# A change to a kernel

A Trainium2 kernel in raw Bass. Each change is traced through the code before it is run; then its result is given, and at the end why.

## The inputs

From the reference program:

~~~python
D_MODEL = 1024
BATCH = 1
SEQ = 1024
DEPTH = 1
HEAD_DIM = 64
SWA_HEADS = 8
SWA_KV_HEADS = 2
SWA_WINDOW = 128
DSA_HEADS = 8
DSA_KV_RANK = 128
IDX_HEADS = 8
IDX_DIM = 64
IDX_TOPK_MAX = 256
DSA_QBLOCK = 128
REL_BUCKETS = 32
REL_MAX_DIST = 128
N_SELF_HEADS = SWA_HEADS + DSA_HEADS
MEM_LEN = 256
MEM_HEADS = 4
MEM_HEAD_DIM = D_MODEL // MEM_HEADS
D_FF = 4 * D_MODEL
DN_ALPHA = (2.0 * DEPTH) ** 0.25
DN_BETA = (8.0 * DEPTH) ** -0.25
LN_EPS = 1e-5
NEG_INF = -1e30
IN_SPLITS = (SWA_HEADS * HEAD_DIM,
             SWA_KV_HEADS * HEAD_DIM,
             SWA_KV_HEADS * HEAD_DIM,
             DSA_HEADS * HEAD_DIM,
             DSA_KV_RANK,
             IDX_HEADS * IDX_DIM,
             IDX_DIM,
             IDX_HEADS)
D_IN = sum(IN_SPLITS)
MIX_WIDTH = (SWA_HEADS + DSA_HEADS) * HEAD_DIM
GRID_W = 64
CTX_LEN = 256
N_MIXERS = 2
M_HEADS = 4
M_DV = D_MODEL // M_HEADS
M_DK = M_DV // 2
M_CHUNK = 128
F_GROUPS = 8
F_GROUP_DIM = D_MODEL // F_GROUPS
def setup_inputs(seed=0):
    out = dict(first_inputs(seed))
    for name, value in second_inputs(seed + 1).items():
        if name != "x":
            out[name + "_2"] = value
    return out
def setup_inputs(seed=0):
    import zlib
    import numpy as np
    out = dict(_drawn_inputs(seed))
    spreads = {}
    factors = {'b_in': 4.199,
     'swa_sinks': 22.079,
     'dsa_kv_norm_g': 6.282,
     'idx_k_ln_g': 5.163,
     'idx_k_ln_b': 8.0,
     'b_o': 2.748,
     'xa_bq': 52.223,
     'xa_bkv': 4.273,
     'xa_bo': 2.711,
     'b_up': 3.939,
     'b_down': 2.961,
     'ffn_conv_b_2': 7.803}
    for name, (base, spread) in spreads.items():
        noise = np.random.default_rng([zlib.crc32(name.encode()), seed]).standard_normal(out[name].shape)
        drawn = base * np.exp(spread * noise) if base else spread * noise
        out[name] = __import__('jax').numpy.asarray(drawn.astype(out[name].dtype))
    for name, factor in factors.items():
        out[name] = (out[name] * factor).astype(out[name].dtype)
    return out
~~~

## The kernel

This version passes the check below. Parts that the changes do not touch are left out, as marked.

~~~python
from contextlib import ExitStack
import numpy as np
import concourse.bass as bass
from concourse import mybir
F32 = mybir.dt.float32
F32R = mybir.dt.float32r
BF16 = mybir.dt.bfloat16
I32 = mybir.dt.int32
ALU = mybir.AluOpType
ACT = mybir.ActivationFunctionType
AX = mybir.AxisListType
P = 128
D = 1024
T = 1024
NT = T // P
# ... lines 16 to 18 left out
NH = 8
# ... lines 20 to 66 left out
PLACES = ("first", "out", "query0", "banded", "ix0", "ix1", "turned", "ada", "query1")
# ... lines 68 to 70 left out
def pick_rounds(n, i):
    g = NH * n + i + NH
    if g < len(FIRST_ROUNDS):
        a = sum(FIRST_ROUNDS[:g])
        return FIRST, a, a + (FIRST_ROUNDS[g] + 1) // 2, a + FIRST_ROUNDS[g]
    m, r = (n + 2, 0) if i == NH - 1 else (n + 1, 4 * i + 4)
    return (m, max(r - 1, 0), r + 1, r + 3 if r + 4 < BITS else BITS) if picking(m) else None
# ... lines 78 to 80 left out
for _slot in A_SLOTS:
    if pick_rounds(*_slot):
        for _job in sign_rounds(*[pick_rounds(*_slot)[j] for j in (0, 1, 3)]):
            UC[_job] = len(UC)
def shared_jobs(n, i):
# ... lines 86 to 98 left out
    if k > FIRST and picking(k):
        jobs["ix0"] = ("ix", k, h, 0)
# ... lines 101 to 127 left out
def build_program(nc, I, out):
    with ExitStack() as ctx:
# ... lines 130 to 213 left out
        den = view(ROWf, 2152, (NH,))
        sd = view(ROWf, 2160, (NH,))
        es = view(ROWf, 2168, (NH,))
# ... lines 217 to 312 left out
        def s(name):
            if name not in S:
                S[name] = sem(name)
            return S[name]
# ... lines 317 to 429 left out
        def _(sp):
# ... lines 431 to 445 left out
            def load_up(g, c, raw, done):
                for half in range(2):
                    sp.dma_start(raw.rearrange("p (k n) -> p k n", k=KC)[:, :, P * half:P * half + P],
                                 w_u[:, bass.ds(g * BW + (P * c + FF2 * half), P)].rearrange("(k p) n -> p k n", p=P)).then_inc(done, 16)
# ... lines 450 to 459 left out
            def mods_out(n):
                job = ("ada", 3 * n + 2)
                sp.wait_ge(u_free[U_BANK[job]], U_AT[job] + 1)
# ... lines 463 to 575 left out
        def _(pe):
# ... lines 577 to 620 left out
            every = slice(None)
# ... lines 622 to 624 left out
            def product_t(n0, b0, x_hi, x_lo, ready=None):
                for j in range(4):
                    w = split_weights(b0 + j)
                    for t in range(NT):
                        if j == 0 and ready:
                            ready(t)
                        product(bank_t(n0 + 8 * j + t)[:, 0:HALF], [(pair(x_hi, x_lo, every, k, slice(t * P, t * P + P)),
# ... lines 632 to 649 left out
            def column_tile(n, b, c, h):
                w = [cut(v[b % 2], b) for v in (WHI, WLO)]
                product(bank(n)[:, 0:BW], [(pair(*w, every, k, slice(c * P, c * P + P)), (XH0[h][:, k, :], XL0[h][:, k, :]))
# ... lines 653 to 677 left out
            for q, (k0, k1) in enumerate(MI_K):
                split_weights(MI0 + q)
                w = [cut(v[(MI0 + q) % 2], MI0 + q) for v in (WHI, WLO)]
                for t in range(NT):
                    n, at = mi_tile(t), slice(t % 4 * P, t % 4 * P + P)
# ... lines 683 to 708 left out
            for h in range(NH):
                hp = slice(DH * (h % 2), DH * (h % 2) + DH)
# ... lines 711 to 719 left out
            def shared(job):
                b, at = U_BANK[job], U_AT[job]
# ... lines 722 to 730 left out
            def freed(job):
                pe.wait_ge(u_free[U_BANK[job]], U_AT[job] + 1)
            def window_logits(m, e):
                o, c0 = shared(("a_log", m, e)), ORDER[m]
                lo, q = max(c0 - 1, 0), slice(c0 * P, c0 * P + P)
                width, r = (c0 + 1 - lo) * P, e % 2
                hp = slice(DH * r, DH * r + DH)
# ... lines 738 to 758 left out
            def index_dots(k, h, c):
                o, hp, b = shared(("ix", k, h, c)), slice(DH * (h % 2), DH * (h % 2) + DH), ORDER[k]
# ... lines 761 to 770 left out
            def latent_query(n, r):
                o, q, hp = shared(("query", n, r)), slice(ORDER[n] * P, ORDER[n] * P + P), slice(DH * r, DH * r + DH)
# ... lines 773 to 822 left out
            for n, i in A_SLOTS:
                g, jobs = NH * n + i, shared_jobs(n, i)
                def job(place):
                    if place in jobs:
                        kinds[jobs[place][0]](*jobs[place][1:])
                if 0 <= g + 1 < NH * NT:
                    sparse_logits(g + 1)
                for place in ("first", "out", "query0", "banded"):
                    job(place)
                if 0 <= g - 1 < NH * NT:
                    sparse_transposes(g - 1)
                job("ix0")
                if 0 <= g - 2 < NH * NT:
                    sparse_values(g - 2)
                for place in ("ix1", "turned", "ada", "query1"):
                    job(place)
# ... lines 839 to 855 left out
            for j in range(2):
                for j2 in (2 * j, 2 * j + 1):
                    w = split_weights(XQ0 + j2)
                    for f in range(2):
                        for h in range(2):
                            o = bank(FT["xq"] + 4 * j2 + 2 * f + h)
                            product(o, [(pair(*w, every, k, slice(f * P, f * P + P)),
# ... lines 863 to 903 left out
            def up1(g):
                for j in range(2):
                    pe.wait_ge(s("w_lo"), g * 4 + (F1 + 1 + j))
                    for f in range(2):
                        for h in range(2):
                            n = FT["up"] + 4 * j + 2 * f + h
                            pe.wait_ge(f_free, g * 8 + (n - 3))
                            product(PS[:, n % 4, :], [(pair(*W_UP[j], every, k, slice(f * P, f * P + P)),
                                                       pair(X_HI, X_LO1, every, k, slice(h * BW, h * BW + BW))) for k in range(KC)]
                                    ).then_inc(f_ready, 1)
            def down1(g, j, t, n):
                pe.wait_ge(t_free, g * 16 + (n - 3))
                product(PS[:, 4 + n % 4, :], [(pair(H_HI, H_LO, every, k, slice(t * P, t * P + P)),
# ... lines 917 to 1040 left out
            for n in range(8):
# ... lines 1042 to 1044 left out
                product(bank(FT["mq"] + n)[:, 0:BW],
                        [(pair(*w, every, k, slice(f * P, f * P + P)), (XM_HI[h][:, k, :], XM_LO[:, k, h * BW:h * BW + BW]))
# ... lines 1047 to 1070 left out
            for h in range(MH):
                for half in range(2):
                    pe.wait_ge(t_free, TT["mk"] + 4)
                    pe.wait_ge(f_free, FT["mkf"] + 4)
                    o = bank(FT["kT"] + 2 * h + half)
                    for j in range(4):
                        m = pe.transpose(o[:, j * P:j * P + P], KK[:, 4 * half + j, h * P:h * P + P], ident[:, :])
# ... lines 1078 to 1096 left out
            def up2_tile(o, part, h, buf):
                return product(o, [(pair(*W_UP[buf], every, k, slice(part * P, part * P + P)),
# ... lines 1099 to 1123 left out
            def terms2(t, ks, c0, buf):
                return [(pair(H_HI, H_LO, every, hidden_slot(c0 + k), slice(t * P, t * P + P)),
# ... lines 1126 to 1161 left out
        def _(act):
            own = [0]
            def mark(ins):
                ins.then_inc(own_act, 1)
                own[0] += 1
            def settled():
                act.wait_ge(own_act, own[0])
# ... lines 1169 to 1224 left out
            def column_out(n, name, dst, f, h):
                empty(n, dst[:, f, BW * h:BW * h + BW], bias=cols[:, COLS[name][0] + f:COLS[name][0] + f + 1])
            for f in range(3):
                column_out(FT["qa1"] + f, "qa", Q[:, 0:4, :], f, 0)
            for i in range(KC, 2 * KC):
                x0_high(i)
            act.activation(cx[:, :, :].rearrange("p k c -> p (k c)"), cols[:, COLS["c"][0]:COLS["c"][1]],
                           ACT.Silu).then_inc(s("cx_ready"), 1)
            act.wait_ge(s("ln_done"), NT)
            attn_in = s("attn_in")
            act.dma_start(mrow[:, 0:P], I["b_in"][0, 640:768].partition_broadcast(P)).then_inc(s("misc_in"), 16)
            act.dma_start(mrow[:, P:2 * P], I["b_in"][0, 1280:1408].partition_broadcast(P)).then_inc(s("misc_in"), 16)
            act.dma_start(mrow[:, 2 * P:MISC], I["b_in"][0, 1920:1992].partition_broadcast(P)).then_inc(s("misc_in"), 16)
            act.dma_start(kvg, I["dsa_kv_norm_g"][0].partition_broadcast(P)).then_inc(s("misc_in"), 16)
            act.dma_start(ikg[:, 0, :], I["idx_k_ln_g"][0].partition_broadcast(P)).then_inc(s("misc_in"), 16)
            act.dma_start(ikg[:, 1, :], I["idx_k_ln_b"][0].partition_broadcast(P)).then_inc(s("misc_in"), 16)
            act.dma_start(wuk, I["dsa_w_uk"][0].rearrange("h c d -> c h d")).then_inc(s("wuk_in"), 16)
            act.dma_start(wuv, I["dsa_w_uv"][0].rearrange("h c d -> c h d")).then_inc(attn_in, 16)
            act.dma_start(sink, I["swa_sinks"][0].partition_broadcast(P)).then_inc(attn_in, 16)
            for i, (f, h) in enumerate(QA_LAST):
                column_out(FT["qa2"] + i, "qa", Q[:, 0:4, :], f, h)
                if i == 3:
                    split_block(2)
            for f in range(4):
                for h in range(2):
                    column_out(FT["iq"] + 2 * f + h, "iq", iqT, f, h)
                    if (f, h) in ((0, 1), (2, 1)):
                        split_block(3 + f // 2)
            for h in range(2):
                a, z = BW * h, BW * h + BW
                empty(FT["ka"] + h, kaS[:, h, :], bias=cols[:, COLS["ka"][0]:COLS["ka"][1]])
                act.wait_ge(f_free, FT["ka"] + h + 1)
                for kv in range(2):
                    for r in range(2):
                        mark(act.activation(kaT[DH * r:DH * r + DH, kv, a:z], kaS[DH * kv:DH * kv + DH, h, :], ACT.Copy))
                if h == 0:
                    split_block(MI0)
            empty(FT["ukT"], wukT.rearrange("p a b -> p (a b)"))
            split_block(MI0 + 1)
            split_block(MI0 + 2)
            act.wait_ge(s("qb_in"), 16)
            act.wait_ge(s("mi_half"), 2)
            act.activation(WHI[QB0 % 2][:, :], QB_RAW, ACT.Copy).then_inc(s("w_hi"), 1)
            split_block(QB0 + 1)
            root(1, 16)
            act.wait_ge(f_ready, FT["qb1"] + 4)
            for f in range(4):
                column_out(FT["qb1"] + f, "qb", Q[:, 4:8, :], f, 1)
            act.wait_ge(s("vb_out"), 32)
            bt = bias_d.tensor
            for g in range(2):
                for h4 in range(2):
                    act.dma_start(bias[:, g * NH + 4 * h4:g * NH + 4 * h4 + 4, :],
                                  bass.AP(bt, (g * NH + 4 * h4) * P * N_BIAS + P - 1,
                                          [[N_BIAS - 1, P], [P * N_BIAS, 4], [1, 2 * P]])).then_inc(attn_in, 16)
            act.dma_start(far, bass.AP(bt, NH * P * N_BIAS, [[0, P], [P * N_BIAS, NH]]), allow_slow_non_contiguous=True).then_inc(attn_in, 16)
            for f in range(2):
                column_out(FT["qb0a"] + f, "qb", Q[:, 4:8, :], f, 0)
            for i, dst in ((0, cT), (2, ikT)):
                for h in range(2):
# ... lines 1285 to 1297 stand in the diff
                o = PS[:, U_BANK[job], :]
                if kind == "a_t":
                    m, b = job[1:]
                    if ORDER[m] == 0:
                        ins = act.activation(PS_T[:, b % 2, 1:4:2, :], o.rearrange("p (a b c) -> p a b c", a=2, b=2)[:, :, 1, :], ACT.Copy)
                    else:
                        ins = act.activation(PS_T[:, b % 2, :, :].rearrange("p a b -> p (a b)"), o, ACT.Copy)
                elif kind == "a_out":
                    m, b = ORDER[job[1]], job[2]
                    ins = act.activation(Q[:, b, m * P:m * P + P], o[:, 0:P], ACT.Copy)
                elif kind == "query":
                    n, r = job[1:]
                    ins = act.activation(QL[:, r:NH:2, :], o.rearrange("p (a b) -> p a b", a=4), ACT.Copy, scale=DH ** -0.5)
                elif kind == "d_out":
                    n = ORDER[job[1]]
                    ins = act.activation(Q[:, 4:8, n * P:n * P + P], o.rearrange("p (a b) -> p a b", a=4), ACT.Copy)
                elif kind == "ix":
                    k, h, c = job[1:]
                    a, z = BW * c, min((ORDER[k] + 1) * P, BW * c + BW)
                    i = NH * (k - FIRST) + h
                    if i >= 2:
                        act.wait_ge(s("ix_s"), i - 1)
                    ins = act.activation(RL[:, h % 2, a:z], o[:, 0:z - a], ACT.Relu, scale=DH ** -0.5)
                else:
                    n, part = job[1] // 3, job[1] % 3
                    if n >= 2 and part == 0:
                        act.wait_ge(s(f"mods_out{n % 2}"), 64 * (n // 2))
                    ins = act.activation(modr[:, n % 2, part, :], o[:, 0:ADA_Q], ACT.Copy)
                ins.then_inc(u_free[U_BANK[job]], 1)
            def count_signs(m, first, last):
                for job in sign_rounds(m, first, last):
                    w = (ORDER[m] + 1) * P
                    act.wait_ge(s("pk_limit"), UC[job] + 1)
                    act.activation(order[:, 0:w], score[:, m % 2, 0:w], ACT.Sign, bias=limit, scale=-1.0,
                                   accum_out=signs).then_inc(s("pk_count"), 1)
            L = (ORDER[FIRST] + 1) * P
            for h in range(NH):
                act.wait_ge(s("ix0_l"), h + 1)
                if h >= 2:
                    act.wait_ge(s("ix_s"), h - 1)
                act.activation(RL[:, h % 2, 0:L], PSf[:, 1024 * (h % 2):1024 * (h % 2) + L], ACT.Relu,
                               scale=DH ** -0.5).then_inc(s("ix0_e"), 1)
            for n, i in A_SLOTS:
                g, jobs = NH * n + i, shared_jobs(n, i)
                def job(place):
                    if place in jobs and jobs[place][0] != "a_log":
                        empty_shared(jobs[place])
                if 0 <= g - 1 < NH * NT:
                    h, L = (g - 1) % NH, (ORDER[(g - 1) // NH] + 1) * P
                    act.wait_ge(s("d_r"), g)
                    act.activation(LG[:, h % 2, 0:L], LG[:, h % 2, 0:L], ACT.Copy, scale=dend[:, h:h + 1]).then_inc(s("d_n"), 1)
                rounds = pick_rounds(n, i)
                for place in ("first", "out", "query0"):
                    job(place)
                if rounds:
                    count_signs(rounds[0], rounds[1], rounds[2])
                if 0 <= g < NH * NT:
                    L = (ORDER[n] + 1) * P
                    act.wait_ge(s("d_m"), g + 1)
                    if g >= 2:
                        act.wait_ge(s("d_t"), g - 1)
                    act.activation(LG[:, g % 2, 0:L], PSf[:, 1024 * (g % 2):1024 * (g % 2) + L], ACT.Exp, bias=nmd[:, i:i + 1],
                                   accum_out=dend[:, i:i + 1]).then_inc(s("d_e"), 1)
                if 0 <= g - 1 < NH * NT:
                    h, L = (g - 1) % NH, (ORDER[(g - 1) // NH] + 1) * P
                    act.wait_ge(s("d_t"), g)
                    if g >= 3:
# ... lines 1365 to 1373 stand in the diff
                    if n2 >= 1:
                        act.wait_ge(u_ready, UJ[("d_out", n2 - 1)] + 1)
# ... lines 1376 to 1383 stand in the diff
                if (n, i) == (NT - 1, 4):
                    split_block(WO0)
            for b in U_COUNT:
                act.wait_ge(u_free[b], U_COUNT[b])
            act.wait_ge(s("resid"), NT)
            for t in range(NT):
                act.activation(Q_HI[:, :, t * P:t * P + P], Q[:, :, t * P:t * P + P], ACT.Copy).then_inc(s("q_hi"), 1)
            split_block(WO0 + 1)
            for j in range(2):
                act.wait_ge(s(f"mods_out{j}"), 64 * 4)
            load_rows((0, I["ln1_g"][0]), (1, I["ln1_b"][0]))
            split_block(WO0 + 2)
            split_block(WO0 + 3)
            def memory_columns(t):
                if t == 5:
                    for k in range(0, KC, 2):
                        empty(FT["memT"] + k // 2, memT[:, k:k + 2, :].rearrange("p a b -> p (a b)"))
            layer_norm(1, memory_columns)
            for f in range(KC):
                empty(FT["xk"] + f, xkT[:, f, :], bias=cols[:, COLS["xk"][0] + f:COLS["xk"][0] + f + 1], width=MEM)
            split_block(XQ0)
            empty_high("xt1", "x1_hi")
            split_block(XQ0 + 1)
            load_rows((0, I["ln2_g"][0]), (1, I["ln2_b"][0]), (2, I["xa_bo"][0]))
            for f in range(KC):
                for h in range(2):
                    empty(FT["xq"] + 2 * f + h, Q[:, f, BW * h:BW * h + BW], bias=cols[:, COLS["xq"][0] + f:COLS["xq"][0] + f + 1])
                    if 2 * f + h in (5, 9, 13):
                        split_block(XQ0 + 2 + (2 * f + h - 5) // 4)
            for i in range(NT + 1):
                if i >= 1:
                    t = i - 1
                    act.wait_ge(s("x_t"), t + 1)
                    act.activation(XPT[:, t % 2, :], PSf[:, 2048 + 1024 * (t % 2):3072 + 1024 * (t % 2)], ACT.Copy).then_inc(s("x_te"), 1)
                if i < NT:
                    act.wait_ge(s("x_m"), i + 1)
                    for h in range(XH):
                        ins = act.activation(XP[:, i % 2, h * MEM:h * MEM + MEM],
                                             PSf[:, 1024 * (i % 2) + h * MEM:1024 * (i % 2) + h * MEM + MEM], ACT.Exp,
                                             bias=xn[:, i % 2, h:h + 1], scale=XD ** -0.5, accum_out=xd[:, i % 2, h:h + 1])
                    ins.then_inc(s("x_p"), 1)
            split_block(XO0 + 1)
            root(2, 2)
            split_block(XO0 + 2)
            split_block(XO0 + 3)
            layer_norm(2)
            empty_high("xt2", "x_hi")
            load_rows((0, I["ln3_g"][0]), (1, I["ln3_b"][0]), (2, I["b_down"][0]))
            with act.Fori(0, N_UP) as g:
                def rectify(m):
                    act.wait_ge(s("hidden1"), g * 8 + (m + 1))
                    act.wait_ge(f_ready, g * 8 + (FT["up"] + m + 1))
                    act.activation(RU[:, m % 4, :], PS[:, (FT["up"] + m) % 4, :], ACT.Relu,
                                   bias=upb[:, m // 4, (m % 4) // 2:(m % 4) // 2 + 1]).then_inc(f_free, 1)
                split(0, g * 48 + loaded(UP0))
                for m in (0, 1):
                    rectify(m)
                split(1, g * 48 + loaded(UP0 + 1))
                for m in (2, 3, 4, 5):
# ... lines 1443 to 1465 left out
            def gate_inputs(name, halves, width):
                act.wait_ge(s("gw_in"), 128)
                for h in range(halves):
                    n, at = FT[name] + h, slice(h * width, h * width + width)
# ... lines 1470 to 1474 left out
            def gates(i, w):
                act.wait_ge(s("g_a"), i + 1)
                mark(act.activation(enm[0:GR, 0:w], bb[0:GR, 0:w], ACT.Exp))
                settled()
                act.activation(enm[0:GR, 0:w], enm[0:GR, 0:w], ACT.Ln, bias=1.0).then_inc(s("g_l"), 1)
            def gates_exp(i, w):
                act.wait_ge(s("g_b"), i + 1)
                mark(act.activation(enm[0:GR, 0:w], tmp[0:GR, 0:w], ACT.Exp, scale=-1.0))
                act.activation(wsr[0:GR, 0:w], lf[0:GR, 0:w], ACT.Exp).then_inc(s("g_e"), 1)
            def weights_ctx(i):
# ... lines 1485 to 1488 left out
                for h in range(MH):
                    ins = act.activation(WIc[:, i % 2, h * P:h * P + P], PS[:, 4, h * P:h * P + P], ACT.Exp,
                                         bias=MPB[:, d * MH + h, c:c + 1], scale=-1.0)
                ins.then_inc(s("m_w"), 1)
            def scan():
                for j, (c, d) in enumerate(X_STEPS):
# ... lines 1495 to 1499 left out
                    for h in range(MH):
                        ins = act.activation(WI[:, i % 2, h * P:h * P + P], PS[:, 0, h * P:h * P + P], ACT.Exp,
# ... lines 1502 to 1504 left out
                    for h in range(MH):
                        ins = act.activation(DD[:, j % 2, h * P:h * P + P], DD[:, j % 2, h * P:h * P + P], ACT.Exp,
# ... lines 1507 to 1512 left out
                    if j >= 2:
                        act.activation(warm, ident[:, 0:1], ACT.Exp)
# ... lines 1515 to 1550 left out
            for h in range(MH):
                for half in range(2):
                    empty(FT["kT"] + 2 * h + half, kT[:, h, BW * half:BW * half + BW])
# ... lines 1554 to 1645 left out
        def _(dve):
            own = [0]
            def mark(ins):
                ins.then_inc(own_dve, 1)
                own[0] += 1
            def settled():
                dve.wait_ge(own_dve, own[0])
# ... lines 1653 to 1661 left out
            def rstd(n, r):
                dve.wait_ge(s("ln_sd"), r)
                mark(dve.reciprocal(rs[:, 0:n], sdv[:, 0:n]))
# ... lines 1665 to 1678 left out
            def tile_rstd(i, t, c=0):
                u = NT * c + t
                dve.wait_ge(s(f"st_s{c}"), NT * i + t + 1)
                mark(dve.reciprocal(rs[:, u:u + 1], sdv[:, u:u + 1]))
# ... lines 1683 to 1764 left out
                settled()
                if b > 0:
                    limit_set(i, dve.scalar_tensor_tensor(limit_i, limit_i, 1 << (b - 1), over_i, ALU.bitwise_xor, ALU.bitwise_xor))
                else:
                    mark(dve.tensor_tensor(limit_i, limit_i, over_i, ALU.bitwise_xor))
            def pick_next(w, v):
                settled()
                mark(dve.scalar_tensor_tensor(over, limit, STEP_UP, limit, ALU.mult, ALU.add))
                settled()
                mark(dve.tensor_scalar(above[:, 0:w], v, over, None, ALU.is_ge, ALU.add, accum_out=cnt))
                settled()
                mark(dve.tensor_scalar(edge, cnt, need, STEP_UP, ALU.is_ge, ALU.mult))
                settled()
                mark(dve.scalar_tensor_tensor(limit, limit, edge, limit, ALU.mult, ALU.add))
            def pick_mask(m, w, v):
                mark(dve.tensor_tensor(edge, limit, side, ALU.mult))
                mark(dve.tensor_scalar(equal[:, 0:w], v, limit, None, ALU.is_equal))
                settled()
                mark(dve.tensor_scalar(above[:, 0:w], v, side, edge, ALU.mult, ALU.is_le))
                settled()
                mark(dve.tensor_scalar(order[:, 0:w], above[:, 0:w], -2.0, float(2 * (w - TOPK)), ALU.mult, ALU.add, accum_out=begun))
                settled()
                mark(dve.tensor_tensor_scan(order[:, 0:w], equal[:, 0:w], equal[:, 0:w], begun, ALU.add, ALU.add))
                settled()
                mark(dve.scalar_tensor_tensor(equal[:, 0:w], order[:, 0:w], 0.0, equal[:, 0:w], ALU.is_le, ALU.mult))
                settled()
                if m >= FIRST + 2:
                    dve.wait_ge(s("d_l"), NH * (m - 1))
                dve.tensor_tensor(MSK[:, m % 2, 0:w], above[:, 0:w], equal[:, 0:w], ALU.subtract).then_inc(s("picked"), 1)
            def pick(m, first, last):
                w = (ORDER[m] + 1) * P
                v = score[:, m % 2, 0:w]
                for i in range(first, last):
                    if i == 0:
                        dve.wait_ge(s("ix_c"), m - FIRST + 1)
                    settled()
                    if i == 0:
                        pick_side(m, w, v)
                    else:
                        pick_bit(m, i, w, v)
                    if i == BITS - 1:
                        pick_next(w, v)
                        settled()
                        pick_mask(m, w, v)
            def window_scores(m, e):
                w0, h0 = P if ORDER[m] == 0 else 0, 4 * (e // 2) + e % 2
                dve.wait_ge(u_ready, UJ[("a_log", m, e)] + 1)
                b = U_BANK[("a_log", m, e)]
                v = PS[:, b, :].rearrange("p (a b) -> p a b", a=2)
                dve.scalar_tensor_tensor(SB[:, h0:h0 + 3:2, w0:], v[:, :, w0:], DH ** -0.5,
                                         bias[:, h0:h0 + 3:2, w0:], ALU.mult, ALU.add).then_inc(u_free[b], 1)
            def window_max(m):
                w0 = P if ORDER[m] == 0 else 0
                for e in range(4):
                    job = ("a_log", m, e)
                    dve.wait_ge(u_free[U_BANK[job]], U_AT[job] + 1)
                mark(dve.tensor_reduce(mx, SB[:, :, w0:], AX.X, ALU.max))
                settled()
                mark(dve.tensor_tensor(mx, mx, sink, ALU.max))
# ... lines 1824 to 1834 stand in the diff
                if k == FIRST:
                    dve.wait_ge(s("ix0_e"), h + 1)
                else:
                    for c in range((L - 1) // BW + 1):
                        job = ("ix", k, h, c)
                        dve.wait_ge(u_free[U_BANK[job]], U_AT[job] + 1)
                if h == 0:
                    dve.tensor_scalar(score[:, k % 2, 0:L], RL[:, 0, 0:L], iwt[:, b, 0:1], None, ALU.mult).then_inc(s("ix_s"), 1)
                else:
                    dve.wait_ge(s("ix_s"), i)
                    dve.scalar_tensor_tensor(score[:, k % 2, 0:L], RL[:, h % 2, 0:L], iwt[:, b, h:h + 1], score[:, k % 2, 0:L],
                                             ALU.mult, ALU.add).then_inc(s("ix_s"), 1)
            for h in range(NH):
                index_sum(FIRST, h)
            dve.wait_ge(s("attn_in"), 16 * 7)
            mark(dve.tensor_tensor(bias[:, NH:2 * NH, :], bias[:, NH:2 * NH, :], over_last(far, 2 * P), ALU.subtract))
            settled()
            for n, i in A_SLOTS:
                g, m = NH * n + i, n + 1
                if 0 <= g < NH * NT:
                    b = ORDER[n]
                    L = (b + 1) * P
                    dve.wait_ge(s("d_l"), g + 1)
                    near = slice(max(b - 1, 0) * P, L)
                    pair = PSf[:, 1024 * (g % 2):1024 * (g % 2) + L]
                    dve.tensor_tensor(pair[:, near], pair[:, near], bias[:, NH + i, (P if b == 0 else 0):], ALU.add).then_inc(s("d_lb"), 1)
# ... lines 1861 to 1882 stand in the diff
                        dve.wait_ge(rows_in, 32 + 16)
                    dve.scalar_tensor_tensor(XR[:, t, :], XR[:, t, :], ALPHA, out_row, ALU.mult, ALU.add).then_inc(s("resid"), 1)
            for t in range(NT):
                v = (slice(None), slice(None), slice(t * P, t * P + P))
                dve.wait_ge(s("q_hi"), t + 1)
                dve.tensor_tensor(Q_LO[v], Q[v], Q_HI[v], ALU.subtract).then_inc(s("q_lo"), 1)
            def x_low(name, sem_, dst, scale=None):
                for h in range(2):
                    v = slice(BW * h, BW * h + BW)
                    for k in range(KC):
                        n = FT[name] + KC * h + k
                        dve.wait_ge(s(sem_), KC * h + k + 1)
                        if scale is None:
                            dve.tensor_tensor(dst[k][:, v], PS[:, n % 4, :], X_HI[:, k, v], ALU.subtract).then_inc(f_free, 1)
                        else:
                            dve.scalar_tensor_tensor(dst[k][:, v], PS[:, n % 4, :], scale(k), X_HI[:, k, v], ALU.mult,
                                                     ALU.subtract).then_inc(f_free, 1)
            def residual(i, name=None):
                dve.wait_ge(rows_in, 32 + 48 * (i + 1))
                for t in range(NT):
                    if name and t % 4 == 0:
                        dve.wait_ge(f_ready, FT[name] + 2 * t + 8)
                    dve.scalar_tensor_tensor(XR[:, t, :], XR[:, t, :], ALPHA, ROW[:, 2, :], ALU.mult,
                                             ALU.add).then_inc(s("resid"), 1)
            def add_tile(name, i, j, t):
                n = TT[name] + 8 * j + t
                dve.wait_ge(s("resid"), NT * i + t + 1)
                dve.wait_ge(t_ready, n + 1)
                v = XR[:, t, HALF * j:HALF * j + HALF]
                ins = dve.tensor_tensor(v, v, PS[:, 4 + n % 4, 0:HALF], ALU.add)
                ins.then_inc(t_free, 1)
                if j == 3:
                    dve.wait_ge(t_free, n + 1)
            dve.wait_ge(rows_in, 32 + 48)
            for j in range(3):
                for t in range(NT):
                    add_tile("wo", 0, j, t)
            layer_norm(1, lambda t: add_tile("wo", 0, 3, t))
            dve.wait_ge(s("mem_in"), 32)
            for j in range(2):
                for t in range(2):
                    n = TT["xv"] + 2 * j + t
                    dve.wait_ge(t_ready, n + 1)
                    dve.tensor_tensor(xv[:, t, BW * j:BW * j + BW], PS[:, 4 + n % 4, :], vrow[:, BW * j:BW * j + BW],
                                      ALU.add).then_inc(t_free, 1)
            x_low("xt1", "x1_hi", X_LO0)
            residual(1, "xt1")
            for i in range(NT + 2):
                if i < NT:
                    dve.wait_ge(s("x_s"), i + 1)
                    mark(dve.tensor_reduce(xm[:, i % 2, :], PSf[:, 1024 * (i % 2):1024 * (i % 2) + 1024]
                                           .rearrange("p (a b) -> p a b", a=XH), AX.X, ALU.max))
                    settled()
                    dve.tensor_scalar(xn[:, i % 2, :], xm[:, i % 2, :], -XD ** -0.5, None, ALU.mult).then_inc(s("x_m"), 1)
                if i >= 2:
                    t = i - 2
                    dve.wait_ge(s("x_o"), t + 1)
                    v = PSf[:, 2048 + 1024 * (t % 2):3072 + 1024 * (t % 2)].rearrange("p (a b) -> p a b", a=8)
                    q = (slice(None), slice(None), slice(t * P, t * P + P))
# ... lines 1942 to 1944 left out
                if i < NT:
                    dve.wait_ge(s("x_p"), i + 1)
                    mark(dve.reciprocal(xd[:, i % 2, :], xd[:, i % 2, :]))
# ... lines 1948 to 1985 left out
            def split_hidden(g):
                for m in range(8):
                    dve.wait_ge(s("squared"), g * 8 + (m + 1))
                    at = (slice(None), m // 2, slice(BW * (m % 2), BW * (m % 2) + BW))
# ... lines 1990 to 2026 left out
            g = slice(0, GR)
# ... lines 2028 to 2049 left out
            def gates_max(steps, MM, first, last):
                for k in range(first, last, 2):
# ... lines 2052 to 2055 left out
                    for e, (c, d) in enumerate(steps[k:k + 2]):
# ... lines 2057 to 2062 left out
                        r = slice(32 * d, 32 * d + 4)
                        mark(dve.tensor_tensor(to, bb[r, last:last + 1], MM[r, last:last + 1], ALU.add))
                    settled()
            def gates_end(w, MM):
                mark(dve.tensor_tensor(tmp[g, 0:w], bb[g, 0:w], MM[g, 0:w], ALU.add))
                for d in range(2):
                    r = slice(32 * d, 32 * d + 4)
# ... lines 2070 to 2089 left out
            def scan():
                for j, (c, d) in enumerate(X_STEPS):
# ... lines 2092 to 2116 left out
                    mark(dve.reciprocal(dn0, dn1))
# ... lines 2118 to 2154 left out
            def head_stats(k):
# ... lines 2156 to 2163 left out
                u = slice(MH * t, MH * t + MH)
# ... lines 2165 to 2167 left out
            def head_rstd(k):
                u = slice(MH * O_TILES[k], MH * O_TILES[k] + MH)
                dve.wait_ge(s("o_sd"), k + 1)
                mark(dve.reciprocal(rs[:, u], sdv[:, u]))
# ... lines 2172 to 2245 left out
            def copy_out(j, t):
                n, at = TT["mout"] + 8 * j + t, slice(HALF * j, HALF * j + HALF)
# ... lines 2248 to 2259 left out
            def new_rstd(t):
                dve.wait_ge(s("x_sd"), t + 1)
                dve.reciprocal(rs[:, NT + t:NT + t + 1], sdv[:, NT + t:NT + t + 1]).then_inc(s("x_rs"), 1)
# ... lines 2263 to 2336 left out
                    if c < 6:
                        split_hidden2(g, c)
                for j in range(2):
                    for t in range(NT):
                        add_down2(g, TT["down2"] + 16 + 8 * j + t, t, j)
                split_hidden2(g, 6)
            for c in range(3, 6):
                convolve2(N_G, c)
                split_hidden2(N_G, c)
            gate_row(128)
            base = TT["down2"] + 16 * (N_G + 1)
            for t in range(NT + 1):
                if t < NT:
                    for i in LAST_ADDS[t]:
                        add_down2(0, base + i, *LAST_TILES[i])
                    dve.wait_ge(t_free, base + LAST_ADDS[t][-1] + 1)
                    tile_stats(t, Q[:, t, :], RMS_EPS, True)
                if t >= 1:
                    branch_scale(5, t - 1)
        @block.gpsimd
        def _(pool):
            pool.memset(relb[0:NB + 1, :], 1.0).then_inc(s("relb_one"), 1)
            pool.memset(ident[:, :], 0.0).then_inc(s("pool_c"), 1)
            pool.wait_ge(s("pool_c"), 1)
            pool.affine_select(out=ident[:, :], in_=ident[:, :], compare_op=ALU.not_equal, fill=1.0, base=0,
                               pattern=[[-1, P]], channel_multiplier=1).then_inc(s("ident_ok"), 1)
            def low(buf, at, width=4 * BW):
                pool.wait_ge(s("w_hi"), at)
                pool.tensor_tensor(WLO[buf][:, 0:width], WRAW[buf][:, 0:width], WHI[buf][:, 0:width], ALU.subtract).then_inc(s("w_lo"), 1)
            def low_block(b):
                low(b % 2, split_count(b), width_of(b))
            def offset(i, beside=None):
                pool.wait_ge(rows_in, 32 + 48 * i)
                for t in range(NT):
                    if i < 3:
                        pool.wait_ge(s("ln_half"), NT * i + min(t + 2, NT))
                    pool.wait_ge(s("ln_scaled"), NT * i + t + 1)
                    pool.tensor_tensor(XR[:, t, :], XR[:, t, :], ROW[:, 1, :], ALU.add).then_inc(s("ln_done"), 1)
                    if beside:
                        beside(t)
            def first_low(t):
                if t in (3, 5):
                    a = P * (t // 4)
                    raw, hi, lo = (cut(v, 0)[:, :, a:a + P] for v in (WRAW[0], WHI[0], WLO[0]))
                    pool.wait_ge(s("w_hi"), 1)
                    pool.tensor_tensor(lo, raw, hi, ALU.subtract).then_inc(s("w_lo_first" if t == 3 else "w_lo"), 1)
            offset(0, first_low)
            for b in range(1, QB0):
                low_block(b)
            pool.wait_ge(s("w_hi"), split_count(QB0))
            pool.tensor_tensor(WLO[QB0 % 2][:, :], QB_RAW, WHI[QB0 % 2][:, :], ALU.subtract).then_inc(s("w_lo"), 1)
            low_block(QB0 + 1)
            def causal(m):
                pool.wait_ge(s("ix_s"), NH * (m - FIRST + 1))
                v = score[:, m % 2, ORDER[m] * P:ORDER[m] * P + P]
                pool.affine_select(out=v, in_=v, compare_op=ALU.is_ge, fill=NEG, base=0,
                                   pattern=[[-1, P]], channel_multiplier=1).then_inc(s("ix_c"), 1)
            causal(FIRST)
            for m in range(NT):
# ... lines 2396 to 2403 stand in the diff
            low_block(WO0 + 2)
            low_block(WO0 + 3)
            offset(1)
            for b in range(XQ0, XO0 + 2):
                low_block(b)
            pool.wait_ge(s("x_oe"), NT)
            pool.memset(GW, 0.0).then_inc(s("gw_zero"), 1)
            pool.memset(gb[0:GR, :], 0.0).then_inc(s("gw_zero"), 1)
            low_block(XO0 + 2)
            low_block(XO0 + 3)
            offset(2)
            pool.wait_ge(s("x_oe"), NT)
            for i in range(4):
                pool.memset(RU[:, i, :], 0.0).then_inc(s("hidden1"), 1)
            with pool.Fori(0, N_UP) as g:
                def square(m):
                    pool.wait_ge(f_free, g * 8 + (FT["up"] + m + 1))
                    v = RU[:, m % 4, :]
                    pool.tensor_tensor(v, v, v, ALU.mult).then_inc(s("squared"), 1)
                low(0, g * 4 + (F1 + 1))
                for m in (0, 1):
                    square(m)
                low(1, g * 4 + (F1 + 2))
                for m in (2, 3, 4, 5):
                    square(m)
                low(0, g * 4 + (F1 + 3))
                for m in (6, 7):
                    square(m)
                low(1, g * 4 + (F1 + 4))
            offset(3)
            pool.wait_ge(s("ln_done"), 4 * NT)
            pool.memset(SEL[0:GR, :, :], 0.0).then_inc(s("pool_c"), 1)
            pool.memset(MASK, 0.0).then_inc(s("pool_c"), 1)
            pool.wait_ge(s("pool_c"), 3)
            pool.affine_select(out=SEL[0:GR, :, :], in_=SEL[0:GR, :, :], compare_op=ALU.not_equal, fill=1.0, base=0,
                               pattern=[[-32, 2], [-1, MH], [0, P]], channel_multiplier=1).then_inc(s("pool_c"), 1)
            pool.affine_select(out=MASK[:, 0, :], in_=MASK[:, 0, :], compare_op=ALU.is_ge, fill=NEG, base=0,
                               pattern=[[1, P]], channel_multiplier=-1).then_inc(s("pool_c"), 1)
            pool.affine_select(out=MASK[:, 1, :], in_=MASK[:, 1, :], compare_op=ALU.is_ge, fill=NEG, base=0,
                               pattern=[[-1, P]], channel_multiplier=1).then_inc(s("pool_c"), 1)
            pool.wait_ge(f_ready, FT["ctxT"] + 4)
            pool.memset(CC, 0.0).then_inc(s("c_zero"), 1)
            pool.memset(VX[:, :, :, DV:V1], 1.0).then_inc(s("v_one"), 1)
            for i in range(4):
                h, k = i // 2, slice(4 * (i % 2), 4 * (i % 2) + 4)
                pool.wait_ge(f_ready, FT["mg"] + h + 1)
                pool.wait_ge(s("xm_hi"), i + 1)
                v = (slice(None), k, slice(h * BW, h * BW + BW))
                pool.tensor_tensor(XM_LO[v], XT[v], XM_HI[h][:, k, :], ALU.subtract).then_inc(s("xm_lo"), 1)
            low_block(MQ0)
            pool.wait_ge(s("g_c"), 1)
            pool.wait_ge(t_free, TT["mv"])
            for i, (c, d) in enumerate(CTX_STEPS):
                if i >= 2:
                    pool.wait_ge(s("m_d"), 4 * i - 4)
                pool.tensor_tensor(KSc[:, i % 2, :].rearrange("p (a b) -> p a b", a=MH), KX[:, c, :].rearrange("p (a b) -> p a b", a=MH),
                                   over_last(COL[:, c, 2, 32 * d:32 * d + 4], DK), ALU.mult).then_inc(s("m_ks"), 1)
                if i == 1:
                    low_block(MQ0 + 1)
# ... lines 2463 to 2468 left out
            for t in MK_LAST:
                pool.wait_ge(f_ready if t < 4 else t_ready, m_tile(2, t) + 1)
                v = (slice(None), slice(None), slice(t * P, t * P + P))
# ... lines 2472 to 2558 left out
~~~

## The check

Each version is built for the chip and then run in the instruction-level simulator with its race detector on. The run must end, and the outputs must be finite and agree with the reference within bounds. A version can fail by a data race, a semaphore race, a deadlock, NaN or inf, wrong values, a read of memory that it has not written, or a refusal by the build. The simulator fills memory that was never written with NaN and refuses most reads of bytes that still belong to an earlier tile. The race detector takes semaphore waits and drains, with what follows from them, as order. Queue order serves between TensorE's matmuls and transposes, except in the row-tile case below; on another engine it does not order a compute instruction's write after an earlier compute instruction's read, whatever the distance. It also counts as data races, when nothing orders them, two engines on one PSUM bank and 32-partition quadrant, reads included; two matmuls from different row tiles of one tiling mode into one bank and quadrant; and two Pool instructions in which different Q7 cores both read or both write the same 16 partitions, the cores being counted from each operand's start partition. A wait on an engine's compute instruction covers its earlier compute instructions. Most reads of SBUF or PSUM bytes last written under another tensor's name are refused, padding included.

## Change 1, to the kernel above

~~~diff
--- before.py
+++ after.py
@@ -1285,13 +1285,13 @@
                     empty(FT["ckT"] + i + h, dst[:, BW * h:BW * h + BW])
             for f in range(2):
                 column_out(FT["qb0b"] + f, "qb", Q[:, 4:8, :], 2 + f, 0)
-            def window_exp(m):
+            def window_exp(m, half):
                 w0 = P if ORDER[m] == 0 else 0
                 act.wait_ge(s("a_m"), m + 1)
-                for h in range(NH):
+                for h in range(4 * half, 4 * half + 4):
                     mark(act.activation(SB[:, h, w0:], SB[:, h, w0:], ACT.Exp, bias=nm[:, h:h + 1],
                                         accum_out=den[:, h:h + 1]))
-                act.activation(es, sd, ACT.Exp).then_inc(s("a_p"), 1)
+                act.activation(es[:, 4 * half:4 * half + 4], sd[:, 4 * half:4 * half + 4], ACT.Exp).then_inc(s("a_p"), 1)
             def empty_shared(job):
                 kind = job[0]
                 act.wait_ge(u_ready, UJ[job] + 1)
@@ -1365,9 +1365,9 @@
                         act.wait_ge(s("d_o"), g - 2)
                     act.activation(PT[:, 8 * (h % 2):8 * (h % 2) + L // P, :].rearrange("p a b -> p (a b)"),
                                    PSf[:, 2048:2048 + L], ACT.Copy).then_inc(s("d_te"), 1)
+                job("ix0")
                 if rounds:
                     count_signs(rounds[0], rounds[2], rounds[3])
-                job("ix0")
                 if 0 <= g - 2 < NH * NT:
                     h, n2 = (g - 2) % NH, (g - 2) // NH
                     act.wait_ge(s("d_o"), g - 1)
@@ -1376,8 +1376,8 @@
                     act.activation(OL[:, h, :], PS[:, 6, 0:P], ACT.Copy).then_inc(s("d_oe"), 1)
                 for place in ("ix1", "turned", "ada", "query1"):
                     job(place)
-                if i == 4 and 0 <= n + 1 < NT:
-                    window_exp(n + 1)
+                if i in (4, 5) and 0 <= n + 1 < NT:
+                    window_exp(n + 1, i - 4)
                 if (n, i) == (NT - 2, NH - 1):
                     act.wait_ge(s("picked"), sum(map(picking, range(NT))))
                     act.dma_start(out_row, I["b_o"][0].partition_broadcast(P)).then_inc(rows_in, 16)
@@ -1824,11 +1824,12 @@
                 settled()
                 mark(dve.tensor_scalar(nm, mx, -1.0, None, ALU.mult))
                 dve.tensor_tensor(sd, sink, mx, ALU.subtract).then_inc(s("a_m"), 1)
-            def window_sum(m):
-                dve.wait_ge(s("a_p"), m + 1)
-                mark(dve.tensor_tensor(den, den, es, ALU.add))
-                settled()
-                dve.reciprocal(den, den).then_inc(s("a_d"), 1)
+            def window_sum(m, half):
+                v = slice(4 * half, 4 * half + 4)
+                dve.wait_ge(s("a_p"), 2 * m + half + 1)
+                mark(dve.tensor_tensor(den[:, v], den[:, v], es[:, v], ALU.add))
+                settled()
+                dve.reciprocal(den[:, v], den[:, v]).then_inc(s("a_d"), 1)
             def index_sum(k, h):
                 b = ORDER[k]
                 L, i = (b + 1) * P, NH * (k - FIRST) + h
@@ -1861,22 +1862,24 @@
                 if 0 <= g < NH * NT:
                     dve.wait_ge(s("d_lb"), g + 1)
                     dve.tensor_reduce(nmd[:, i:i + 1], pair, AX.X, ALU.max, negate=True).then_inc(s("d_m"), 1)
+                rounds = pick_rounds(n, i)
+                if rounds and rounds[1] > 0:
+                    pick(rounds[0], rounds[1], rounds[2])
                 if n + 2 > FIRST and picking(n + 2):
                     index_sum(n + 2, i)
+                if rounds and rounds[1] == 0:
+                    pick(rounds[0], rounds[1], rounds[2])
                 if i == 4 and 0 <= m < NT:
                     window_max(m)
-                rounds = pick_rounds(n, i)
-                if rounds:
-                    pick(rounds[0], rounds[1], rounds[2])
                 if i < 4 and 0 <= m < NT:
                     window_scores(m, i)
                 if 0 <= g < NH * NT:
                     dve.wait_ge(s("d_e"), g + 1)
                     dve.reciprocal(dend[:, i:i + 1], dend[:, i:i + 1]).then_inc(s("d_r"), 1)
+                if i in (5, 6) and 0 <= m < NT:
+                    window_sum(m, i - 5)
                 if rounds:
                     pick(rounds[0], rounds[2], rounds[3])
-                if i == 5 and 0 <= m < NT:
-                    window_sum(m)
                 t = g - NH * (NT - 1) - 2
                 if 0 <= t < NT:
                     if t == 0:
@@ -2396,8 +2399,8 @@
                 if m > FIRST and picking(m):
                     causal(m)
                 w0 = P if ORDER[m] == 0 else 0
-                pool.wait_ge(s("a_d"), m + 1)
                 for h in (0, 4):
+                    pool.wait_ge(s("a_d"), 2 * m + h // 4 + 1)
                     pool.tensor_tensor(SB[:, h:h + 4, w0:], SB[:, h:h + 4, w0:], over_last(den[:, h:h + 4], 2 * P - w0), ALU.mult).then_inc(s("a_r"), 1)
             low_block(WO0)
             low_block(WO0 + 1)
~~~

### Trace

1. The hunks, in order.
 - ACT `window_exp(m, half)`: four heads per call. It touches `SB`, `den`, and slices of `es` and `sd`; `a_p` now rises twice per window.
 - ACT slot: `job("ix0")` moves before the second `count_signs`. This touches `RL`, a shared PSUM bank and `u_free`.
 - ACT slot: `window_exp` runs at i = 4 and i = 5.
 - DVE `window_sum(m, half)`: waits for `a_p` at 2m+half+1, handles a four-column slice of `den` and `es`, and `a_d` rises twice per window.
 - DVE slot: the first `pick` moves before `index_sum` when its first round is above 0. `window_max` now follows it. `window_sum` runs at i = 5 and 6, before the second `pick`.
 - Pool: the `a_d` wait moves inside the half loop, at 2m + h//4 + 1.

2. Semaphore arithmetic for `a_p`. For m = 0 (n = -1), ACT raises it to 1 at slot 4 and to 2 at slot 5; DVE waits for 1 at slot 5 and for 2 at slot 6. For m = 3 the values are 7 and 8 on both sides, and for m = 7 (n = 6) they are 15 and 16. One engine increments in its own order, so no other increment can meet these waits. The guards `0 <= n + 1 < NT` and `0 <= m < NT` agree.

3. `a_d`: DVE reaches 2m+1 and 2m+2. Pool waits 2m+0+1 for h = 0 and 2m+1+1 for h = 4. The counts match for m = 0, 3 and 7. `a_r` still rises twice per window, so its printed meaning is unchanged.

4. Can half 0 of `den` be read before it is complete? The four exponentials with `accum_out=den[:, h:h + 1]` precede the `es` activation that carries `a_p`, and a wait on that instruction covers the earlier ones. DVE then adds, calls `settled()`, and takes the reciprocal over `v` only. ACT's half 1 writes columns 4 to 7 meanwhile, which are different bytes. Pool's `SB[:, 0:4]` and ACT's `SB[:, 4:8]` are also disjoint.

5. Can `nm` or `sd` be replaced before half 1 reads them at slot 5? `window_max(m+1)` comes eight slots later. Before it, DVE has executed `dve.wait_ge(s("a_p"), 2 * m + half + 1)` with half = 1, which covers every ACT read. For `es`, ACT's next write waits for `a_m` at m+2, which DVE raises after its additions for window m.

6. Does ACT overwrite `den` in the next window while Pool still reads it? Pool's reads end in `a_r`. ACT empties the `a_t` jobs of window m, whose transposes read the scaled `SB`. The transposes' own waits are left out. Splitting `a_d` does not move the point after which Pool's two products count as finished, `a_r` at 2m+2.

7. Pick against the index sums: does moving `pick` forward read unfinished scores? Round 0 is the case. At i = 7, `pick_rounds` gives m = n+2 with (0, 1, 3), so `rounds[1] == 0` and the pick stays after `index_sum(n + 2, 7)`. The wait for `ix_c` needs Pool's `causal`, which needs that last sum. At i = 0, rounds are (3, 5, 7) for m = n+1. That pick reads `score[:, (n+1) % 2]`, while `index_sum` writes `score[:, n % 2]`, so the bytes differ.

8. Write after read on DVE for the first sum of k = n+2: it overwrites the scores of window n, whose mask was made at slot (n-1, 6). `pick_mask` settles after its last read of `v`, before this sum, so the order holds without the displaced pick.

9. Could ACT and DVE block each other across the swap? In a slot, ACT runs count first, exp, `ix0`, count second, `ix1`. DVE runs pick first, `index_sum`, pick second. In the old order DVE's `index_sum` preceded both picks, while ACT emptied `ix0` after both counts. With picks of m = n+1 and sums of n+2 in one slot, a sum needing its own slot's `ix0` would have stuck where sign rounds existed. So the job must run ahead; the lead stands in lines left out.
 - Lead of one: ACT's wait `ix_s >= i - 1` is met by an earlier DVE slot, and `index_sum` needs the previous slot's `ix1`.
 - Lead of two: ACT's `ix0` needs this slot's sum. DVE does it after pick first and before pick second, which fits ACT's count first, `ix0`, count second.
 - At i = 7 the sum precedes both picks, which is also consistent.
 A lead of three would close a cycle, since ACT's previous slot would need a sum now behind pick first; nothing printed shows one.

10. Pool's loop: `causal(m)`, then both products of m, then `causal(m+1)`. DVE reaches `ix_c` for m+1 at slot (m-1, 7), after both sums of m at slots 5 and 6. Pool can therefore reach it.

11. Does delaying half 1 by a slot starve TensorE? DVE's half 1 at slot 6 first waits for that slot's `d_e`. ACT's exp needs the slot's logits, which PE issues one slot earlier, and the first, out and query0 jobs. A transpose needing half 1 would block if PE met it in slot 5 or in the `first` place of slot 6. In `turned` of slot 6 or later it would not: ACT's exp precedes that place, and PE's `sparse_logits` is already issued. The `a_t` placement and its `a_r` threshold are left out. `SB` heads 4 to 7 are rewritten only at e = 2 and 3 of the following n, which leaves room for late placement. The printed lines show no cycle.

12. DVE at slot 4 runs pick first, `index_sum`, `window_max`, then pick second. ACT's half 0 follows its second count and waits for `a_m`, which `window_max` raises. At slot 5, DVE's half 0 needs only ACT's slot 4. At slot 6, half 1 needs only ACT's slot 5, whose second count needs DVE's slot 5 picks. None points backward.

13. PSUM and operands: the moved `ix0` keeps its `u_ready` wait and releases the same bank, and PE's job order is untouched. The Trainium skill lets a vector scalar operand be read as [P, 1], and the new slices change no dtype, partition or memory. No new bytes are allocated.

14. Weighing: the data, counts and round-0 case close. The riskiest new access is Pool's half-0 product beside ACT's half-1 exponentials; `pool.wait_ge(s("a_d"), 2 * m + h // 4 + 1)` and disjoint heads close it. The remaining doubt is a deadlock through unseen job placement. The forecast is a pass.

Verdict before the run: it passes the check (chance of passing: 80 in 100).

### Result

The version passed the check.

## Why change 1 passed

A near version deadlocked:

~~~text
DeadlockException: Deadlock detected!
simulate(): machine quiescent with 7 timeline(s) still parked — deadlock:
  Core 0: PL waits for DVE, DVE waits for PL.
  The program has branches, so an instruction said to be still to come may never run.
  Core 0: PL is stuck at I-20079 (RegisterMove, just before kernel.py:2393): ix_s (Sem208) is 15 and must be >= 16. DVE I-15916 (TensorScalarPtr, kernel.py:1846) would add 1, but comes 9 instructions after I-15902, where DVE is stuck; 32 more instructions would add to it.
[cut]
~~~

From that version to this one:

~~~diff
--- before.py
+++ after.py
@@ -1864,8 +1864,10 @@
                     dve.tensor_reduce(nmd[:, i:i + 1], pair, AX.X, ALU.max, negate=True).then_inc(s("d_m"), 1)
                 rounds = pick_rounds(n, i)
-                if rounds:
+                if rounds and rounds[1] > 0:
                     pick(rounds[0], rounds[1], rounds[2])
                 if n + 2 > FIRST and picking(n + 2):
                     index_sum(n + 2, i)
+                if rounds and rounds[1] == 0:
+                    pick(rounds[0], rounds[1], rounds[2])
                 if i == 4 and 0 <= m < NT:
                     window_max(m)
~~~

The easiest break is round 0 of a new pick. In the slot with `i == NH - 1`, `pick_rounds` gives `(m, 0, 1, 3)` with m = n + 2, the same window whose eighth `index_sum` falls in that slot. `pick` at round 0 waits with `dve.wait_ge(s("ix_c"), m - FIRST + 1)`. Pool raises `ix_c` in `causal`, only after `pool.wait_ge(s("ix_s"), NH * (m - FIRST + 1))`.

The rule comes from the code: DVE cannot issue that eighth sum while an earlier instruction on its queue waits for its result. The line that keeps this right is `if rounds and rounds[1] == 0:`, placed after `index_sum`.

The near version ran every first pick ahead of the sum. Its message shows `ix_s` at 15 where 16 is needed: 8 sums for FIRST and 7 for the next window. DVE I-15916 would supply the sixteenth, but comes 9 instructions after I-15902, where DVE is stuck. The message does not name that wait, but it says that DVE waits for Pool, and `ix_c` is the one wait on Pool printed in `pick`.

For later rounds the early pick works on window n + 1 while the sum fills n + 2. ACT's `job("ix0")` now precedes the second `count_signs`, as DVE's sum precedes its second pick.

On a chip. No chip run of this version is shown, and a pass in the simulator leaves that open.

The trace in hindsight. The forecast was right. Step 7 decided it, by keeping the round-0 pick behind the eighth sum. Step 12 is false in "DVE's half 0 needs only ACT's slot 4" and "half 1 needs only ACT's slot 5". With g in range, both `window_sum` calls also sit behind `dve.wait_ge(s("d_e"), g + 1)`, so they need the same slot's ACT exponential, as step 11 says for half 1. No printed line closes a cycle there, since ACT's exponential waits for neither `window_sum` nor `a_d`. In step 5 the eight slots run from `window_max(m)`; from half 1's read at slot 5 it is seven, and the `a_p` wait gives the order either way. Steps 6, 9 and 11 rested on left-out job placement and PE waits, and step 8's mask slot on the unprinted `BITS`. The pass settles for the simulator that step 9's lead and step 11's transposes close no cycle.

To carry over. When work is moved ahead of another step on one engine's queue, check each round for a wait that another engine can meet only after the step just overtaken; here round 0 alone needed the old order.
